# A change to a kernel

A Trainium2 kernel in Tile. Each change is traced through the code before it is run; then its result is given, and at the end why.

## The inputs

From the reference program:

~~~python
D_MODEL = 1024
BATCH = 1
SEQ = 512
DEPTH = 2
CHUNK = 64
Q_BLOCK = 128
EPS = 1e-6
ROPE_THETA = 10000.0
SB_HEAD_DIM = 64
SB_WIDTH = D_MODEL // 2
SB_HEADS = SB_WIDTH // SB_HEAD_DIM
DF_HEAD_DIM = 64
DF_WIDTH = D_MODEL - SB_WIDTH
DF_HEADS = DF_WIDTH // (2 * DF_HEAD_DIM)
MIX_WIDTH = SB_WIDTH + DF_WIDTH
PROJ_WIDTH = 3 * SB_WIDTH + 3 * DF_WIDTH
D_FF = 4 * D_MODEL
kernel_name = "hybrid_stickbreak_diffattn_sqrelu"
_drawn_inputs = setup_inputs
def setup_inputs(seed: int = 0) -> dict:
    key = jax.random.key(seed)
    ks = jax.random.split(key, 14)
    f32 = jnp.float32
    out_scale = (2.0 * DEPTH) ** -0.5
    x = jax.random.normal(ks[0], (BATCH, SEQ, D_MODEL), f32)
    w_in = jax.random.normal(ks[1], (DEPTH, D_MODEL, PROJ_WIDTH), f32) * D_MODEL ** -0.5
    w_o = jax.random.normal(ks[2], (DEPTH, MIX_WIDTH, D_MODEL), f32) * (MIX_WIDTH ** -0.5) * out_scale
    attn_norm = 1.0 + 0.02 * jax.random.normal(ks[3], (DEPTH, D_MODEL), f32)
    subln_norm = 1.0 + 0.02 * jax.random.normal(ks[4], (DEPTH, 2 * DF_HEAD_DIM), f32)
    lam_q1 = 0.1 * jax.random.normal(ks[5], (DEPTH, DF_HEAD_DIM), f32)
    lam_k1 = 0.1 * jax.random.normal(ks[6], (DEPTH, DF_HEAD_DIM), f32)
    lam_q2 = 0.1 * jax.random.normal(ks[7], (DEPTH, DF_HEAD_DIM), f32)
    lam_k2 = 0.1 * jax.random.normal(ks[8], (DEPTH, DF_HEAD_DIM), f32)
    mlp_norm = 1.0 + 0.02 * jax.random.normal(ks[9], (DEPTH, D_MODEL), f32)
    w_ff1 = jax.random.normal(ks[10], (DEPTH, D_MODEL, D_FF), f32) * D_MODEL ** -0.5
    w_ff2 = jax.random.normal(ks[11], (DEPTH, D_FF, D_MODEL), f32) * (D_FF ** -0.5) * out_scale
    final_norm = 1.0 + 0.02 * jax.random.normal(ks[12], (D_MODEL,), f32)
    return {"x": x, "w_in": w_in, "w_o": w_o, "attn_norm": attn_norm,
            "subln_norm": subln_norm, "lam_q1": lam_q1, "lam_k1": lam_k1,
            "lam_q2": lam_q2, "lam_k2": lam_k2, "mlp_norm": mlp_norm,
            "w_ff1": w_ff1, "w_ff2": w_ff2, "final_norm": final_norm}
def setup_inputs(seed=0):
    import zlib
    import numpy as np
    out = dict(_drawn_inputs(seed))
    spreads = {}
    factors = {'attn_norm': 4.3, 'subln_norm': 8.0, 'mlp_norm': 3.566, 'final_norm': 2.888}
    for name, (base, spread) in spreads.items():
        noise = np.random.default_rng([zlib.crc32(name.encode()), seed]).standard_normal(out[name].shape)
        drawn = base * np.exp(spread * noise) if base else spread * noise
        out[name] = __import__('jax').numpy.asarray(drawn.astype(out[name].dtype))
    for name, factor in factors.items():
        out[name] = (out[name] * factor).astype(out[name].dtype)
    return out
~~~

## The kernel

This version passes the check below. Parts that the changes do not touch are left out, as marked.

~~~python
import math
from contextlib import ExitStack
import concourse.bass as bass
import concourse.tile as tile
from concourse import mybir
from concourse.masks import make_identity
from concourse._compat import with_exitstack
F32 = mybir.dt.float32
F32R = mybir.dt.float32r
BF16 = mybir.dt.bfloat16
AF = mybir.ActivationFunctionType
ALU = mybir.AluOpType
AX = mybir.AxisListType
PSUM = bass.MemoryType.PSUM
P = 128
S = 512
D = 1024
L = 2
FF = 4096
KC = D // P
FC = FF // P
HC = FC // 2
# ... lines 23 to 30 stand in the diff
    units = []
    def qk(l, cq, ck, b):
        units.append(("p", l, cq + b * P))
        units.append(("p", l, ck + b * P))
    def vv(l, cb):
        for eh in range(2):
            for j in range(2):
                units.append(("v", l, cb + eh * 256, j))
    for l in range(L):
        for item in ORDER:
            if item[0] == "v":
                vv(l, DFV if item[1] == "d" else SBV)
            elif item[0] == "d":
                qk(l, DFQ, DFK, int(item[1]))
            else:
                qk(l, SBQ, SBK, int(item[1]))
        for half in (1, 0):
            for j in range(4):
                units.append(("o", l, half, j))
        for half in range(2):
            for f in range(HC):
                units.append(("1", l, half * HC + f))
# ... lines 53 to 90 stand in the diff
        i = self.used
        assert _UNITS[i][0] == kind
        self.used += 1
        self.do_split(i + 2)
        return self.tiles.pop(i)
@with_exitstack
def trunk(ctx, tc, xT, w, gains, lamv, cos, sin, out):
    nc = tc.nc
    cp = ctx.enter_context(tc.tile_pool(name="cp", bufs=1))
    wraw = ctx.enter_context(tc.tile_pool(name="wraw", bufs=3))
    wspl = ctx.enter_context(tc.tile_pool(name="wspl", bufs=2))
    ps = ctx.enter_context(tc.tile_pool(name="ps", bufs=2, space=PSUM))
    def bank(tag, name, bufs=2):
        return ps.tile([P, 512], F32, tag=tag, name=name, bufs=bufs)
    W = _Weights(nc, w, wraw, wspl)
# ... lines 106 to 115 stand in the diff
    nc.vector.memset(ones, 1.0)
    mhalf = cp.tile([P, 4], F32, tag="mhalf", name="mhalf")
    nc.vector.memset(mhalf, -0.5)
    edge = cp.tile([P, S], F32, tag="edge", name="edge")
    nc.gpsimd.memset(edge[:, 0:384], 0.0)
    nc.vector.tensor_copy(edge[:, 384:512], ident)
    ind = cp.tile([1, P], BF16, tag="ind", name="ind")
    nc.vector.memset(ind[:, 0:64], 1.0)
    nc.vector.memset(ind[:, 64:128], 0.0)
    neg = cp.tile([1, 64], BF16, tag="neg", name="neg")
# ... lines 126 to 155 stand in the diff
    sq = cp.tile([P, S], F32, tag="sq", name="sq")
    rcol = cp.tile([P, 4], F32, tag="rcol", name="rcol")
    rbc = cp.tile([P, S], F32, tag="rbc", name="rbc")
    ms = cp.tile([P, 4], F32, tag="ms", name="ms")
    chi = cp.tile([P, 4], F32R, tag="chi", name="chi")
    clo = cp.tile([P, 4], F32, tag="clo", name="clo")
    dg_hi = cp.tile([P, S], F32R, tag="dgh", name="dg_hi")
    dg_lo = cp.tile([P, S], F32R, tag="dgl", name="dg_lo")
    ones_r = cp.tile([P, P], F32R, tag="onesr", name="ones_r")
    nc.vector.memset(ones_r.bitcast(F32), 1.0)
    def split(hi, lo, src):
        nc.scalar.activation(hi, src, AF.Copy)
        nc.vector.tensor_tensor(out=lo, in0=src, in1=hi.bitcast(F32), op=ALU.subtract)
    def make_h(c, g):
        nc.scalar.activation(h_hi[:, c, :], x[:, c, :], AF.Copy, scale=g)
# ... lines 171 to 182 stand in the diff
            nc.tensor.matmul(pt[:, j : j + 1], src[:, j * P : (j + 1) * P], ones, start=True, stop=True)
        nc.vector.tensor_scalar(out=ms, in0=pt[:, 0:4], scalar1=inv_n, scalar2=EPS, op0=ALU.mult, op1=ALU.add)
        nc.gpsimd.tensor_tensor(out=col, in0=ms, in1=mhalf, op=ALU.pow)
        nc.vector.tensor_copy(chi, col)
        nc.vector.tensor_sub(clo, col, chi.bitcast(F32))
        idb = ident.unsqueeze(1).to_broadcast([P, 4, P])
        eng.tensor_mul(
            dg_hi.rearrange("p (j t) -> p j t", j=4), idb, chi.bitcast(F32).unsqueeze(2).to_broadcast([P, 4, P]))
        eng.tensor_mul(
            dg_lo.rearrange("p (j t) -> p j t", j=4), idb, clo.unsqueeze(2).to_broadcast([P, 4, P]))
    def rms_b(bc, name):
        pb = bank("t", "rb_" + name)
        nc.tensor.matmul(pb, ones_r, dg_hi, start=True, stop=False)
        nc.tensor.matmul(pb, ones_r, dg_lo, start=False, stop=True)
        nc.scalar.copy(bc, pb)
    def three(pt, a, b, first, last):
        ah, al = a
        bh, bl = b
        nc.tensor.matmul(pt, ah, bh, start=first, stop=False)
        nc.tensor.matmul(pt, ah, bl, start=False, stop=False)
        nc.tensor.matmul(pt, al, bh, start=False, stop=last)
    def hpair(c):
        return h_hi[:, c, :], h_lo[:, c, :]
    def wpair(u, c, n=P):
        return u[0][:, c * n : (c + 1) * n], u[1][:, c * n : (c + 1) * n]
    def block(name):
        pt = bank("mm", name, 3)
        u = W.next("p" if name[0] == "p" else "1")
        for c in range(KC):
# ... lines 212 to 217 stand in the diff
            a2 = actx.enter_context(tc.tile_pool(name=f"a2{l}", bufs=2))
            md_hi = ap_.tile([P, 4, S], F32R, tag="mdh", name=f"mdh{l}")
            md_lo = ap_.tile([P, 4, S], F32R, tag="mdl", name=f"mdl{l}")
            vs = ap_.tile([P, 4, 8, P], F32R, tag="vs", name=f"vs{l}")
            vd_hi = ap_.tile([P, 4, 512], F32R, tag="vdh", name=f"vdh{l}")
            vd_lo = ap_.tile([P, 4, 512], F32R, tag="vdl", name=f"vdl{l}")
            ms_hi, ms_lo = vd_hi, vd_lo
            zt = []
            for i in range(2):
                zh = ap_.tile([P, 512], F32R, tag=f"zh{i}", name=f"zh{l}_{i}")
                zl = ap_.tile([P, 512], F32R, tag=f"zl{i}", name=f"zl{l}_{i}")
                nc.gpsimd.memset(zh[:, 0:128].bitcast(F32), 0.0)
                nc.gpsimd.memset(zl[:, 0:128].bitcast(F32), 0.0)
                zt.append((zh, zl))
# ... lines 232 to 244 stand in the diff
                            c = 4 * j + cc
                            for tb in range(4):
                                hh = h_hi[:, c, tb * P : (tb + 1) * P]
                                hl = h_lo[:, c, tb * P : (tb + 1) * P]
# ... lines 249 to 282 stand in the diff
                    nc.scalar.activation(qa[0:64, :], t[0:64, :], AF.Copy, scale=SCALE)
                    nc.scalar.activation(qb[64:128, :], t[64:128, :], AF.Copy, scale=SCALE)
                    for lo, hi, src in ((qa[64:128, :], qa[0:64, :], t[0:64, :]),
                                        (qb[0:64, :], qb[64:128, :], t[64:128, :])):
                        nc.vector.scalar_tensor_tensor(
                            out=lo, in0=src, scalar=SCALE, in1=hi.bitcast(F32), op0=ALU.mult, op1=ALU.subtract)
                    return qa, qb
                ka = a2.tile([P, S], F32R, tag="ka", name="ka" + nm)
                kb = a2.tile([P, S], F32R, tag="kb", name="kb" + nm)
                kl = a2.tile([P, S], F32R, tag="kl", name="kl" + nm)
                nc.scalar.activation(ka[0:64, :], t[0:64, :], AF.Copy)
                nc.scalar.activation(kb[64:128, :], t[64:128, :], AF.Copy)
                for r0, hi in ((0, ka), (64, kb)):
                    nc.vector.tensor_tensor(
                        out=kl[r0 : r0 + 64, :], in0=t[r0 : r0 + 64, :], in1=hi[r0 : r0 + 64, :].bitcast(F32),
                        op=ALU.subtract)
                nc.scalar.activation(ka[64:128, :], t[0:64, :], AF.Copy)
                nc.scalar.activation(kb[0:64, :], t[64:128, :], AF.Copy)
                return ka, kb, kl
            def scores(pt, st, m, i, mask):
                wd = P * (i + 1)
                wp = max(wd, 256)
                q = st["q"][m]
                k = st["k"][m]
                kl = st["k"][2]
                rows = slice(64 * m, 64 * m + 64)
                qs = slice(i * P, (i + 1) * P)
                nc.tensor.matmul(pt[:, 0:wp], q[:, qs], k[:, 0:wp], start=True, stop=False)
                if mask:
                    nc.tensor.matmul(pt[:, wd - 64 : wd], ind, neg, start=False, stop=False)
# ... lines 313 to 327 stand in the diff
                    nc.gpsimd.memset(C[:, wd : wd + 1], 0.0)
                    nc.vector.tensor_tensor_scan(
                        out=C[:, 0:wd][:, ::-1], data0=keep[:, 0:wd][:, ::-1], data1=edge[:, S - wd : S][:, ::-1],
                        initial=0.0, op0=ALU.mult, op1=ALU.add)
                    nc.gpsimd.tensor_mul(sig[:, 0:wd], sig[:, 0:wd], C[:, 1 : wd + 1])
                    u["w"].append(sig)
# ... lines 334 to 340 stand in the diff
                    nm = f"{l}d{b}{i}"
                    sm = a2.tile([P, 6], F32, tag="sm", name="sm" + nm, bufs=4)
                    pr = []
# ... lines 344 to 350 stand in the diff
                            p[:, 0:wd], pt[:, 0:wd], AF.Exp, bias=sm[:, m : m + 1], accum_out=sm[:, 2 + m : 3 + m])
                        pr.append(p)
                    nc.vector.reciprocal(sm[:, 4:6], sm[:, 2:4])
                    nc.vector.tensor_mul(sm[:, 5:6], sm[:, 5:6], nlam[:, l : l + 1])
                    nc.gpsimd.tensor_mul(pr[0][:, 0:wd], pr[0][:, 0:wd], sm[:, 4:5].to_broadcast([P, wd]))
                    nc.vector.scalar_tensor_tensor(
                        out=pr[0][:, 0:wd], in0=pr[1][:, 0:wd], scalar=sm[:, 5:6], in1=pr[0][:, 0:wd],
                        op0=ALU.mult, op1=ALU.add)
                    u["w"].append(pr[0])
                    yield max(wd, 256) * 4 * MMC
            def s2(u):
                half = u["half"]
                nm = f"{l}{u['kind']}{u['b']}{u['m']}{half}"
                u["wT"] = {}
                for bk in range(half + 1):
                    zed = bk == half
                    pt = bank("t", f"T{nm}{bk}")
                    for kk in (1, 0):
                        kb = 2 * bk + kk
                        for qi in range(2):
                            if kb > 2 * half + qi:
                                continue
                            off = (1 - kk) * 256 + qi * P
                            nc.tensor.transpose(pt[:, off : off + P], u["w"][qi][:, kb * P : (kb + 1) * P], ident)
                    if zed:
                        zh, zl = zt[zn[0] % 2]
                        zn[0] += 1
                        a = 128
                    else:
                        zh = a2.tile([P, 512], F32R, tag="fh", name="fh" + nm, bufs=1)
                        zl = a2.tile([P, 512], F32R, tag="fl", name="fl" + nm, bufs=1)
                        a = 0
                    split(zh[:, a:512], zl[:, a:512], pt[:, a:512])
                    for kk in range(2):
                        u["wT"][2 * bk + kk] = (
                            zh[:, (1 - kk) * 256 : (2 - kk) * 256], zl[:, (1 - kk) * 256 : (2 - kk) * 256])
                yield (7 if half else 3) * 0.11
            heads = {}
            def s3(u):
                half, b, m, kind = u["half"], u["b"], u["m"], u["kind"]
                key = (kind, b, m)
                if half == 0:
                    heads[key] = bank("o", f"O{l}{kind}{b}{m}", 1)
                o = heads[key][:, half * 256 : half * 256 + 256]
                n = 2 * half + 2
                for kb in range(n):
                    wh, wl = u["wT"][kb]
                    if kind == "s":
                        v = vs[:, kb, 2 * b + m, :]
                        nc.tensor.matmul(o, v, wh, start=(kb == 0), stop=False)
                        nc.tensor.matmul(o, v, wl, start=False, stop=(kb == n - 1))
                    else:
                        three(o, (vd_hi[:, kb, b * P : (b + 1) * P], vd_lo[:, kb, b * P : (b + 1) * P]), (wh, wl),
                              kb == 0, kb == n - 1)
                if half == 1:
# ... lines 406 to 412 stand in the diff
                        nc.vector.tensor_add(mt[64 * m : 64 * m + 64, :], o[0:64, :], oc)
# ... lines 414 to 429 stand in the diff
                for half in range(2):
                    units.append({"kind": "d", "b": b, "m": 0, "half": half})
            for b in range(4):
# ... lines 433 to 442 stand in the diff
                    out=os_, in0=os_, scalar=gsub[:, l : l + 1], in1=rb, op0=ALU.mult, op1=ALU.mult)
                split(md_hi[:, b, :], md_lo[:, b, :], os_)
# ... lines 445 to 473 stand in the diff
                    for dd in range(2):
                        db = 2 * j + dd
                        pt = bank("mm", f"wo{l}{half}{db}", 3)
                        for e in range(4):
                            a = u[0][:, e * 256 + dd * P : e * 256 + dd * P + P]
                            b_ = u[1][:, e * 256 + dd * P : e * 256 + dd * P + P]
                            mh, ml = (md_hi, md_lo) if half else (ms_hi, ms_lo)
                            three(pt, (a, b_), (mh[:, e, :], ml[:, e, :]), e == 0, e == 3)
                            if e == 1:
                                yield 6 * 0.216
                        nc.vector.tensor_add(x[:, db, :], x[:, db, :], pt)
                        if half == 0:
                            make_h(db, gcol("mlp", l, db))
                            add_sq(db, db == 0)
                        yield 6 * 0.216
            def dense():
# ... lines 490 to 496 stand in the diff
            at = attn()
            done = spent = 0.0
# ... lines 499 to 504 stand in the diff
                        live = False
                    elif c == 0:
                        break
# ... lines 508 to 513 stand in the diff
            for _ in wo(0):
                pass
        with ExitStack() as fctx:
            fp = fctx.enter_context(tc.tile_pool(name=f"ff{l}", bufs=20))
            f2 = fctx.enter_context(tc.tile_pool(name=f"f2{l}", bufs=2))
            last = l == L - 1
            def evict_u(pt, half, f, us):
                t = f2.tile([P, S], F32, tag="t", name=f"ft{l}{half}{f}")
                uu = f2.tile([P, S], F32, tag="u", name=f"fu{l}{half}{f}")
                hi = fp.tile([P, S], F32R, tag="uh", name=f"uh{l}{half}{f}")
                lo = fp.tile([P, S], F32R, tag="ul", name=f"ul{l}{half}{f}")
                nc.vector.scalar_tensor_tensor(out=t, in0=pt, scalar=0.0, in1=rbc, op0=ALU.max, op1=ALU.mult)
                nc.scalar.activation(uu, t, AF.Square)
                split(hi, lo, uu)
                us.append((hi, lo))
            for half in range(2):
                us = []
                for f in range(HC):
                    step = 0
                    for pt in block(f"f{l}_{half}_{f}"):
                        if half == 0 and (f, step) == (0, 3):
                            rms_a(ssq, 1.0 / D, rcol, f"m{l}", nc.vector)
                        if half == 0 and (f, step) == (1, 1):
                            rms_b(rbc, f"m{l}")
                        step += 1
                    if half == 0 and f == 0:
                        first = pt
# ... lines 541 to 569 stand in the diff
            blk = w_in[l, 512 * u[3] : 512 * u[3] + 512, u[2] : u[2] + 256]
        elif kind == "p":
# ... lines 572 to 584 stand in the diff
    gains = np.concatenate([an.reshape(L * KC, P), mn.reshape(L * KC, P), fn.reshape(KC, P), sn], 0)
    lam = np.stack([np.asarray(inputs[k]) for k in ("lam_q1", "lam_k1", "lam_q2", "lam_k2")], 1)
    inv = (1.0 / (np.float32(10000.0) ** (np.arange(0, 64, 2, dtype=np.float32) / np.float32(64)))).astype(np.float32)
    ang = (np.arange(S, dtype=np.float32)[None, :] * inv[:, None]).astype(np.float64)
    cs, sn_ = np.cos(ang).astype(np.float32), np.sin(ang).astype(np.float32)
    return {
        "xT": xT,
        "w": wu,
        "gains": np.ascontiguousarray(gains.T),
        "lamv": np.ascontiguousarray(lam.reshape(-1)),
        "cos": np.concatenate([cs] * 4, 0),
        "sin": np.concatenate([-sn_, sn_] * 2, 0),
    }
def kernel(**inputs):
# ... lines 599 to 606 left out
    for name, a in laid.items():
        arrays[f"in_{name}"] = a
        args.append(nc.dram_tensor(f"in_{name}", a.shape, _mybir.dt.from_np(a.dtype), kind="ExternalInput").ap())
    args.append(nc.dram_tensor("out_xT", (KC, P, S), F32, kind="ExternalOutput").ap())
# ... lines 611 to 615 left out
~~~

## The check

Each version is built for the chip and then run in the instruction-level simulator with its race detector on. The run must end, and the outputs must be finite and agree with the reference within bounds. A version can fail by a data race, a semaphore race, a deadlock, NaN or inf, wrong values, a read of memory that it has not written, or a refusal by the build. The simulator fills memory that was never written with NaN and refuses most reads of bytes that still belong to an earlier tile. Tile gives a tile its slot at its first write; tiles of one tag take their slots in the order in which the code first writes them, while other ready work may be reordered; a deadlock over slots is found when the kernel is built.

## Change 1, to the kernel above

~~~diff
--- before.py
+++ after.py
@@ -23,8 +23,12 @@
 EPS = 1e-6
 SCALE = 0.125
 NEG = -1.0e30
+END = 2
 MMC = 0.000422
 ORDER = ("vd", "d0", "d1", "d2", "vs", "d3", "s0", "s1", "s2", "s3")
+LAG2, LAG3, KSB = 2, 3, 7
+MTB = 1
+DLY_R, DLY_D, DLY_S = 3.5, 3.0, 3.5
 LEAD, TAIL, ATT, DENSE = 20.0, 2.0, 54.0, 145.0
 SBQ, SBK, SBV, DFQ, DFK, DFV = (i * 512 for i in range(6))
 def _unit_list():
@@ -53,38 +57,51 @@
             for db in range(KC):
                 for s in range(2):
                     units.append(("2", l, half, db, s))
+            if (l, half) == (L - 1, 1):
+                for f in range(FC - END, FC):
+                    units.append(("e", l, f))
     return units
 _UNITS = _unit_list()
+def _ff2_rows(u):
+    n = HC - END if (u[1], u[2]) == (L - 1, 1) else HC
+    a = u[2] * HC + u[4] * (n // 2)
+    return a, a + n // 2
 class _Weights:
     def __init__(self, nc, dram, rawp, splp):
         self.nc, self.dram, self.rawp, self.splp = nc, dram, rawp, splp
         self.loaded = self.split = self.used = 0
         self.raw, self.tiles = {}, {}
         self.depth = 3
+    def parts(self, i):
+        u = _UNITS[i]
+        if u[0] == "2":
+            a, b = _ff2_rows(u)
+            return [(0, (b - a) * P)]
+        return [(0, 1024)]
     def load(self, n):
         while self.loaded < min(n, len(_UNITS)):
             i = self.loaded
             t = self.rawp.tile([P, 1024], F32, tag="raw", name=f"raw{i}")
-            if i < 2:
-                self.nc.sync.dma_start(t[:, 0:512], self.dram[i][:, 0:512])
-                self.nc.sync.dma_start(t[:, 512:1024], self.dram[i][:, 512:1024])
-            else:
-                self.nc.sync.dma_start(t, self.dram[i])
+            for a, b in self.parts(i):
+                self.nc.sync.dma_start(t[:, a:b], self.dram[i][:, a:b])
             self.raw[i] = t
             self.loaded += 1
+    def split_part(self, i, a, b):
+        nc = self.nc
+        if i not in self.tiles:
+            hi = self.splp.tile([P, 1024], F32R, tag="whi", name=f"whi{i}")
+            lo = self.splp.tile([P, 1024], F32R, tag="wlo", name=f"wlo{i}")
+            self.tiles[i] = (hi, lo)
+        hi, lo = self.tiles[i]
+        raw = self.raw[i]
+        nc.scalar.activation(hi[:, a:b], raw[:, a:b], AF.Copy)
+        nc.vector.tensor_tensor(out=lo[:, a:b], in0=raw[:, a:b], in1=hi[:, a:b].bitcast(F32), op=ALU.subtract)
     def do_split(self, n):
-        nc = self.nc
         while self.split < min(n, len(_UNITS)):
             i = self.split
             self.load(i + 1)
-            hi = self.splp.tile([P, 1024], F32R, tag="whi", name=f"whi{i}")
-            lo = self.splp.tile([P, 1024], F32R, tag="wlo", name=f"wlo{i}")
-            raw = self.raw.pop(i)
-            parts = ((0, 512), (512, 1024)) if i < 2 else ((0, 1024),)
-            for a, b in parts:
-                nc.scalar.activation(hi[:, a:b], raw[:, a:b], AF.Copy)
-                nc.vector.tensor_tensor(out=lo[:, a:b], in0=raw[:, a:b], in1=hi[:, a:b].bitcast(F32), op=ALU.subtract)
-            self.tiles[i] = (hi, lo)
+            for a, b in self.parts(i):
+                self.split_part(i, a, b)
             self.split += 1
             self.load(i + self.depth)
     def next(self, kind):
@@ -106,10 +123,13 @@
     x = cp.tile([P, KC, S], F32, tag="x", name="x")
     g_all = cp.tile([P, 42], F32, tag="g", name="g_all")
     nc.scalar.dma_start(g_all, gains)
-    nc.scalar.dma_start(x[:, 0, :], xT[0])
-    W.load(1)
-    for c in range(1, KC):
-        nc.scalar.dma_start(x[:, c, :], xT[c])
+    raws = [wraw.tile([P, 1024], F32, tag="raw", name=f"raw{i}") for i in range(2)]
+    for c in range(KC):
+        i, a = c // 4, (c % 4) * 256
+        nc.sync.dma_start(x[:, c, :], xT[c])
+        nc.sync.dma_start(raws[i][:, a : a + 256], w[i][:, a : a + 256])
+    W.raw = dict(enumerate(raws))
+    W.loaded = 2
     ident = cp.tile([P, P], F32, tag="ident", name="ident")
     make_identity(nc, ident)
     ones = cp.tile([P, 1], F32, tag="ones", name="ones")
@@ -126,30 +146,11 @@
     nc.vector.memset(neg, NEG)
     cos_t = cp.tile([P, S], F32, tag="cos", name="cos_t")
     sin_t = cp.tile([P, S], F32, tag="sin", name="sin_t")
-    nc.gpsimd.dma_start(cos_t, cos)
-    nc.gpsimd.dma_start(sin_t, sin)
     def gcol(which, l, c):
         i = {"attn": l * 8, "mlp": 16 + l * 8, "final": 32, "sub": 40 + l}[which] + c
         return g_all[:, i : i + 1]
     nlam = cp.tile([P, L], F32, tag="nlam", name="nlam")
     gsub = cp.tile([P, L], F32, tag="gsub", name="gsub")
-    with tc.tile_pool(name="lamp", bufs=1) as lp:
-        lam_in = lp.tile([P, L * 4 * 64], F32, tag="lamin", name="lam_in")
-        nc.gpsimd.dma_start(lam_in, lamv.partition_broadcast(P))
-        lam4 = lam_in.rearrange("p (l j d) -> p l j d", l=L, j=4)
-        lam_pr = lp.tile([P, L, 2, 64], F32, tag="lampr", name="lam_pr")
-        lam_sm = lp.tile([P, L, 2], F32, tag="lamsm", name="lam_sm")
-        lam_ex = lp.tile([P, L, 2], F32, tag="lamex", name="lam_ex")
-        for l in range(L):
-            for m in range(2):
-                nc.vector.tensor_mul(lam_pr[:, l, m, :], lam4[:, l, 2 * m, :], lam4[:, l, 2 * m + 1, :])
-                nc.vector.tensor_reduce(out=lam_sm[:, l, m : m + 1], in_=lam_pr[:, l, m, :], axis=AX.X, op=ALU.add)
-        nc.scalar.activation(lam_ex.rearrange("p l m -> p (l m)"), lam_sm.rearrange("p l m -> p (l m)"), AF.Exp)
-        for l in range(L):
-            li = 0.8 - 0.6 * math.exp(-0.3 * l)
-            nc.vector.tensor_sub(nlam[:, l : l + 1], lam_ex[:, l, 1:2], lam_ex[:, l, 0:1])
-            nc.vector.tensor_scalar_add(nlam[:, l : l + 1], nlam[:, l : l + 1], -li)
-            nc.vector.tensor_scalar_mul(gsub[:, l : l + 1], gcol("sub", l, 0), 1.0 - li)
     h_hi = cp.tile([P, KC, S], F32R, tag="h_hi", name="h_hi")
     h_lo = cp.tile([P, KC, S], F32R, tag="h_lo", name="h_lo")
     ssq = cp.tile([P, S], F32, tag="ssq", name="ssq")
@@ -171,12 +172,12 @@
         nc.vector.scalar_tensor_tensor(
             out=h_lo[:, c, :], in0=x[:, c, :], scalar=g, in1=h_hi[:, c, :].bitcast(F32),
             op0=ALU.mult, op1=ALU.subtract)
-    def add_sq(c, first):
+    def add_sq(c, first, eng=nc.gpsimd):
         if first:
             nc.scalar.activation(ssq, x[:, c, :], AF.Square)
         else:
             nc.scalar.activation(sq, x[:, c, :], AF.Square)
-            nc.gpsimd.tensor_tensor(out=ssq, in0=ssq, in1=sq, op=ALU.add)
+            eng.tensor_tensor(out=ssq, in0=ssq, in1=sq, op=ALU.add)
     def rms_a(src, inv_n, col, name, eng):
         pt = bank("t", "rs_" + name)
         for j in range(4):
@@ -212,6 +213,61 @@
             three(pt, wpair(u, c), hpair(c), c == 0, c == KC - 1)
             if c % 2 == 1:
                 yield pt if c == KC - 1 else None
+    def constants(a2):
+        nc.sync.dma_start(cos_t, cos)
+        nc.sync.dma_start(sin_t, sin)
+        lam_in = a2.tile([P, L * 4 * 64], F32, tag="t", name="lam_in", bufs=3)
+        nc.sync.dma_start(lam_in, lamv.partition_broadcast(P))
+        lam4 = lam_in.rearrange("p (l j d) -> p l j d", l=L, j=4)
+        lam_pr = a2.tile([P, L, 2, 128], F32, tag="t", name="lam_pr", bufs=3)[:, :, :, 0:64]
+        lam_sm = cp.tile([P, L, 2], F32, tag="lamsm", name="lam_sm")
+        lam_ex = cp.tile([P, L, 2], F32, tag="lamex", name="lam_ex")
+        for l in range(L):
+            for m in range(2):
+                nc.vector.tensor_mul(lam_pr[:, l, m, :], lam4[:, l, 2 * m, :], lam4[:, l, 2 * m + 1, :])
+                nc.vector.tensor_reduce(out=lam_sm[:, l, m : m + 1], in_=lam_pr[:, l, m, :], axis=AX.X, op=ALU.add)
+        nc.scalar.activation(lam_ex.rearrange("p l m -> p (l m)"), lam_sm.rearrange("p l m -> p (l m)"), AF.Exp)
+        for l in range(L):
+            li = 0.8 - 0.6 * math.exp(-0.3 * l)
+            nc.vector.tensor_sub(nlam[:, l : l + 1], lam_ex[:, l, 1:2], lam_ex[:, l, 0:1])
+            nc.vector.tensor_scalar_add(nlam[:, l : l + 1], nlam[:, l : l + 1], -li)
+            nc.vector.tensor_scalar_mul(gsub[:, l : l + 1], gcol("sub", l, 0), 1.0 - li)
+    def finale(us, pool):
+        ws = [W.next("e") for _ in range(END)]
+        for t in range(2):
+            tk = slice(256 * t, 256 * t + 256)
+            for db in range(KC):
+                pt = bank("mm", f"fe{t}{db}", 3)[:, 0:256]
+                for f in range(END):
+                    three(pt, wpair(ws[f], db), [r[:, tk] for r in us[f]], f == 0, f == END - 1)
+                nc.vector.tensor_add(x[:, db, tk], x[:, db, tk], pt)
+                if db == 0:
+                    nc.scalar.activation(ssq[:, tk], x[:, db, tk], AF.Square)
+                else:
+                    nc.scalar.activation(sq[:, tk], x[:, db, tk], AF.Square)
+                    nc.vector.tensor_add(ssq[:, tk], ssq[:, tk], sq[:, tk])
+                nc.scalar.activation(x[:, db, tk], x[:, db, tk], AF.Copy, scale=gcol("final", 0, db))
+        for t in range(2):
+            tk = slice(256 * t, 256 * t + 256)
+            pt = bank("t", f"rs_f{t}")
+            for j in range(2):
+                sl = slice(256 * t + j * P, 256 * t + j * P + P)
+                nc.tensor.matmul(pt[:, j : j + 1], ssq[:, sl], ones, start=True, stop=True)
+            m = pool.tile([P, 2], F32, tag="fm", name=f"fm{t}")
+            r = pool.tile([P, 2], F32, tag="fr", name=f"fr{t}")
+            nc.vector.tensor_scalar(out=m, in0=pt[:, 0:2], scalar1=1.0 / D, scalar2=EPS, op0=ALU.mult, op1=ALU.add)
+            nc.gpsimd.tensor_tensor(out=r, in0=m, in1=mhalf[:, 0:2], op=ALU.pow)
+            pb = bank("s", f"rb_f{t}")
+            for j in range(2):
+                nc.tensor.matmul(
+                    pb[:, j * P : (j + 1) * P], r[:, j : j + 1].to_broadcast([P, P]), ident, start=True, stop=True)
+            nc.scalar.copy(rbc[:, tk], pb[:, 0:256])
+            for c in range(0, KC, 2):
+                y = pool.tile([P, 2, 256], F32, tag="y", name=f"y{t}{c}", bufs=4)
+                for k in range(2):
+                    eng = nc.gpsimd if (c, k) in ((0, 1), (4, 0), (6, 1)) else nc.vector
+                    eng.tensor_mul(y[:, k, :], x[:, c + k, tk], rbc[:, tk])
+                nc.sync.dma_start(out[c : c + 2, :, tk].rearrange("c p t -> p c t"), y)
     for l in range(L):
         with ExitStack() as actx:
             ap_ = actx.enter_context(tc.tile_pool(name=f"at{l}", bufs=1))
@@ -232,13 +288,29 @@
             zn = [0]
             if l == 0:
                 for c in range(KC):
+                    W.split_part(c // 4, (c % 4) * 256, (c % 4) * 256 + 256)
                     make_h(c, gcol("attn", 0, c))
-                    add_sq(c, c == 0)
-                    if c == 0:
-                        W.do_split(1)
+                W.split = 2
+                W.load(3)
+                for c in range(KC):
+                    add_sq(c, c == 0, nc.vector)
+                constants(a2)
+            def vevict(kind, eh, pv):
+                for tb in range(4):
+                    r = rcol[:, tb : tb + 1]
+                    src = pv[tb // 2][:, (tb % 2) * 256 : (tb % 2) * 256 + 256]
+                    if kind == "d":
+                        hi, lo = (t[:, tb, eh * 256 : eh * 256 + 256] for t in (vd_hi, vd_lo))
+                    else:
+                        hi, lo = (vs[:, tb, eh * 4 : eh * 4 + 4, a : a + 64] for a in (0, 64))
+                        src = src.rearrange("p (h e) -> p h e", h=4)
+                    nc.scalar.activation(hi, src, AF.Copy, scale=r)
+                    nc.vector.scalar_tensor_tensor(
+                        out=lo, in0=src, scalar=r, in1=hi.bitcast(F32), op0=ALU.mult, op1=ALU.subtract)
             def vproj(kind, norm):
                 for eh in range(2):
-                    pv = [bank("mm", f"pv{l}{kind}{eh}{i}", 3) for i in range(2)]
+                    tags = (("mm", 3), ("s", 2) if norm and eh else ("mm", 3))
+                    pv = [bank(t, f"pv{l}{kind}{eh}{i}", n) for i, (t, n) in enumerate(tags)]
                     for j in range(2):
                         u = W.next("v")
                         for cc in range(4):
@@ -249,34 +321,40 @@
                                 o = pv[tb // 2][:, (tb % 2) * 256 : (tb % 2) * 256 + 256]
                                 three(o, (hh, hl), wpair(u, cc, 256), c == 0 and tb % 2 == 0, c == KC - 1 and tb % 2 == 1)
                             yield 12 * 0.108
-                        if norm and eh == 0 and j == 1:
-                            rms_a(ssq, 1.0 / D, rcol, f"a{l}", nc.vector)
-                    if norm and eh == 1:
+                            if norm and eh == 1 and c == 2:
+                                rms_a(ssq, 1.0 / D, rcol, f"a{l}", nc.vector)
+                                vevict(kind, 0, old)
+                    if norm and eh == 0:
+                        old = pv
+                        continue
+                    if norm:
                         rms_b(rbc, f"a{l}")
-                    for tb in range(4):
-                        r = rcol[:, tb : tb + 1]
-                        src = pv[tb // 2][:, (tb % 2) * 256 : (tb % 2) * 256 + 256]
-                        if kind == "d":
-                            hi, lo = (t[:, tb, eh * 256 : eh * 256 + 256] for t in (vd_hi, vd_lo))
-                        else:
-                            hi, lo = (vs[:, tb, eh * 4 : eh * 4 + 4, a : a + 64] for a in (0, 64))
-                            src = src.rearrange("p (h e) -> p h e", h=4)
-                        nc.scalar.activation(hi, src, AF.Copy, scale=r)
-                        nc.vector.scalar_tensor_tensor(
-                            out=lo, in0=src, scalar=r, in1=hi.bitcast(F32), op0=ALU.mult, op1=ALU.subtract)
+                    vevict(kind, eh, pv)
             stacks = {}
             def evict_qk(pt, kind, b, which):
                 nm = f"{l}{kind}{b}{which}"
-                t = a2.tile([P, S], F32, tag="t", name="t" + nm)
+                t = a2.tile([P, S], F32, tag="t", name="t" + nm, bufs=3)
                 nc.vector.tensor_mul(t, pt, rbc)
-                if kind == "d":
-                    sw = a2.tile([P, S], F32, tag="sw", name="sw" + nm, bufs=1)
-                    for a in (0, 64):
-                        nc.sync.dma_start(sw[a : a + 32, :], t[a + 32 : a + 64, :])
-                        nc.sync.dma_start(sw[a + 32 : a + 64, :], t[a : a + 32, :])
-                    nc.gpsimd.tensor_mul(t, t, cos_t)
+                if kind == "s":
+                    stacks[(kind, b, which)] = stack(t, nm, which)
+                    if which == "k":
+                        ready[(kind, b)] = clock[0] + DLY_S
+                    return
+                sw = a2.tile([P, S], F32, tag="sw", name="sw" + nm, bufs=1)
+                tc_ = a2.tile([P, S], F32, tag="t", name="c" + nm, bufs=3)
+                for a in (0, 64):
+                    nc.sync.dma_start(sw[a : a + 32, :], t[a + 32 : a + 64, :])
+                    nc.sync.dma_start(sw[a + 32 : a + 64, :], t[a : a + 32, :])
+                nc.gpsimd.tensor_mul(tc_, t, cos_t)
+                def rest():
                     nc.gpsimd.tensor_mul(sw, sw, sin_t)
-                    nc.vector.tensor_add(t, t, sw)
+                    nc.vector.tensor_add(tc_, tc_, sw)
+                    stacks[(kind, b, which)] = stack(tc_, nm, which)
+                    if which == "k":
+                        ready[(kind, b)] = clock[0] + DLY_D
+                later.append((clock[0] + DLY_R, rest))
+            later = []
+            def stack(t, nm, which):
                 if which == "q":
                     qa = a2.tile([P, S], F32R, tag="qa", name="qa" + nm)
                     qb = a2.tile([P, S], F32R, tag="qb", name="qb" + nm)
@@ -313,15 +391,15 @@
                 nc.tensor.matmul(pt[:, 0:wp], q[rows, qs], kl[rows, 0:wp], start=False, stop=True)
             def s1_sb(u):
                 b, m, half = u["b"], u["m"], u["half"]
-                st = stacks[("s", b)]
+                st = {w: stacks[("s", b, w)] for w in "qk"}
                 u["w"] = []
                 for i in (2 * half, 2 * half + 1):
                     wd = P * (i + 1)
                     nm = f"{l}s{b}{m}{i}"
                     pt = bank("s", "S" + nm)
                     scores(pt, st, m, i, False)
-                    keep = a2.tile([P, S], F32, tag="ks", name="keep" + nm, bufs=5)
-                    sig = a2.tile([P, S], F32, tag="ks", name="sig" + nm, bufs=5)
+                    keep = a2.tile([P, S], F32, tag="ks", name="keep" + nm, bufs=KSB)
+                    sig = a2.tile([P, S], F32, tag="ks", name="sig" + nm, bufs=KSB)
                     C = a2.tile([P, S + 1], F32, tag="C", name="C" + nm)
                     nc.scalar.activation(keep[:, 0:wd], pt[:, 0:wd], AF.Sigmoid, scale=-1.0)
                     nc.scalar.activation(sig[:, 0:wd], pt[:, 0:wd], AF.Sigmoid)
@@ -334,7 +412,7 @@
                     yield max(wd, 256) * 2 * MMC
             def s1_df(u):
                 b, half = u["b"], u["half"]
-                st = stacks[("d", b)]
+                st = {w: stacks[("d", b, w)] for w in "qk"}
                 u["w"] = []
                 for i in (2 * half, 2 * half + 1):
                     wd = P * (i + 1)
@@ -344,7 +422,7 @@
                     for m in range(2):
                         pt = bank("s", f"S{nm}{m}")
                         scores(pt, st, m, i, True)
-                        p = a2.tile([P, S], F32, tag="ks", name=f"p{nm}{m}", bufs=5)
+                        p = a2.tile([P, S], F32, tag="ks", name=f"p{nm}{m}", bufs=KSB)
                         nc.vector.tensor_reduce(
                             out=sm[:, m : m + 1], in_=pt[:, 0:wd], axis=AX.X, op=ALU.max, negate=True)
                         nc.scalar.activation(
@@ -406,7 +484,7 @@
                     o = heads.pop(key)
                     if kind == "s":
                         if m == 0:
-                            heads[("mt", b)] = a2.tile([P, S], F32, tag="mt", name=f"mt{l}{b}")
+                            heads[("mt", b)] = a2.tile([P, S], F32, tag="mt", name=f"mt{l}{b}", bufs=MTB)
                         mt = heads[("mt", b)]
                         oc = a2.tile([64, S], F32, tag="oc", name=f"oc{l}{b}{m}")
                         nc.scalar.copy(oc, o[64:128, :])
@@ -414,16 +492,12 @@
                         if m == 1:
                             split(ms_hi[:, b, :], ms_lo[:, b, :], mt)
                     else:
-                        os_ = a2.tile([P, S], F32, tag="mt", name=f"os{l}{b}")
+                        os_ = a2.tile([P, S], F32, tag="mt", name=f"os{l}{b}", bufs=MTB)
                         sqo = a2.tile([P, S], F32, tag="oc", name=f"sqo{l}{b}")
                         nc.scalar.activation(sqo, o, AF.Square)
                         nc.scalar.copy(os_, o)
                         rc = a2.tile([P, 4], F32, tag="rc", name=f"rc{l}{b}")
-                        yield n * 256 * 3 * MMC
-                        rms_a(sqo, 1.0 / P, rc, f"d{l}{b}", nc.gpsimd)
-                        late.append((b, os_))
-                        yield 0.3
-                        return
+                        late.append((b, os_, sqo, rc))
                 yield n * 256 * (2 if kind == "s" else 3) * MMC
             units = []
             for b in range(4):
@@ -433,10 +507,17 @@
                 for m in range(2):
                     for half in range(2):
                         units.append({"kind": "s", "b": b, "m": m, "half": half})
-            ready = set()
+            ready = {}
+            clock = [0.0]
+            def ok(key):
+                return ready.get(key, 1e9) <= clock[0]
             late = []
+            def start_norm():
+                b, os_, sqo, rc = late[0]
+                rms_a(sqo, 1.0 / P, rc, f"d{l}{b}", nc.gpsimd)
+                return 0.43
             def finish():
-                b, os_ = late.pop(0)
+                b, os_, _, _ = late.pop(0)
                 rb = a2.tile([P, S], F32, tag="oc", name=f"rb{l}{b}")
                 rms_b(rb, f"d{l}{b}")
                 nc.vector.scalar_tensor_tensor(
@@ -445,29 +526,30 @@
                 return 0.43
             def attn():
                 n = len(units)
-                for i in range(n + 2):
-                    fin = bool(late)
+                stage = 0
+                for i in range(n + LAG3):
+                    stage = stage + 1 if late else 0
                     if i < n:
                         u = units[i]
-                        while (u["kind"], u["b"]) not in ready:
+                        while not ok((u["kind"], u["b"])):
                             yield 0
                         yield from (s1_sb if u["kind"] == "s" else s1_df)(u)
-                    if 0 <= i - 1 < n:
-                        yield from s2(units[i - 1])
-                    if fin:
+                    if stage == 1:
+                        yield start_norm()
+                    if 0 <= i - LAG2 < n:
+                        yield from s2(units[i - LAG2])
+                    if stage == 2:
                         yield finish()
-                    if 0 <= i - 2 < n:
-                        while "v" + units[i - 2]["kind"] not in ready:
+                        stage = 0
+                    if 0 <= i - LAG3 < n:
+                        while not ok("v" + units[i - LAG3]["kind"]):
                             yield 0
-                        yield from s3(units[i - 2])
+                        yield from s3(units[i - LAG3])
             def qk(kind, b):
-                st = {}
                 for which in ("q", "k"):
                     for pt in block(f"p{l}{kind}{b}{which}"):
                         yield 6 * 0.216
-                    st[which] = evict_qk(pt, kind, b, which)
-                stacks[(kind, b)] = st
-                ready.add((kind, b))
+                    evict_qk(pt, kind, b, which)
             def wo(half):
                 for j in range(4):
                     u = W.next("o")
@@ -490,7 +572,7 @@
                 for item in ORDER:
                     if item[0] == "v":
                         yield from vproj(item[1], item[1] == "d")
-                        ready.add(item)
+                        ready[item] = clock[0] + 1.5
                     else:
                         yield from qk(item[0], int(item[1]))
                 yield from wo(1)
@@ -499,6 +581,9 @@
             live = True
             for cost in dense():
                 done += cost
+                clock[0] = done + spent
+                while later and later[0][0] <= clock[0]:
+                    later.pop(0)[1]()
                 while live and done - LEAD > 0 and spent < ATT * (done - LEAD) / (DENSE - LEAD - TAIL):
                     c = next(at, None)
                     if c is None:
@@ -508,6 +593,7 @@
                     else:
                         spent += c
             left = 0.0
+            clock[0] = 1e8
             for c in at:
                 left += c
             print("attn", l, "dense", done, "spent", spent, "left", left)
@@ -541,29 +627,25 @@
                         continue
                     for pt, f in ([(first, 0), (pt, 1)] if (half, f) == (0, 1) else [(pt, f)]):
                         evict_u(pt, half, f, us)
+                fin = last and half == 1
+                n = HC - END if fin else HC
                 for db in range(KC):
                     pt = bank("mm", f"f2_{l}{half}{db}", 3)
                     for s in range(2):
                         u = W.next("2")
-                        for f in range(8):
-                            three(pt, wpair(u, f), us[s * 8 + f], s == 0 and f == 0, s == 1 and f == 7)
+                        for f in range(n // 2):
+                            g = s * (n // 2) + f
+                            three(pt, wpair(u, f), us[g], g == 0, g == n - 1)
                     nc.vector.tensor_add(x[:, db, :], x[:, db, :], pt)
-                    if half == 1:
-                        if not last:
-                            make_h(db, gcol("attn", l + 1, db))
+                    if half == 1 and not last:
+                        make_h(db, gcol("attn", l + 1, db))
                         add_sq(db, db == 0)
-            if last:
-                rms_a(ssq, 1.0 / D, rcol, "fin", nc.vector)
-                rms_b(rbc, "fin")
-                for c in range(KC):
-                    y = f2.tile([P, S], F32, tag="y", name=f"y{c}", bufs=4)
-                    nc.vector.scalar_tensor_tensor(
-                        out=y, in0=x[:, c, :], scalar=gcol("final", 0, c), in1=rbc, op0=ALU.mult, op1=ALU.mult)
-                    nc.sync.dma_start(out[c], y)
+                if fin:
+                    finale(us[n:], f2)
 def _layout(inputs):
     import numpy as np
     w_in, w_o, w1, w2 = (np.asarray(inputs[k]) for k in ("w_in", "w_o", "w_ff1", "w_ff2"))
-    wu = np.empty((len(_UNITS), P, 1024), np.float32)
+    wu = np.zeros((len(_UNITS), P, 1024), np.float32)
     for i, u in enumerate(_UNITS):
         kind, l = u[0], u[1]
         if kind == "v":
@@ -572,13 +654,16 @@
             blk = w_in[l, :, u[2] : u[2] + P]
         elif kind == "o":
             blk = w_o[l, 512 * u[2] : 512 * u[2] + 512, 256 * u[3] : 256 * u[3] + 256]
+        elif kind == "e":
+            blk = w2[l, u[2] * P : u[2] * P + P]
         elif kind == "1":
             blk = w1[l, :, P * u[2] : P * u[2] + P]
         else:
-            r = (u[2] * HC + u[4] * 8) * P
-            blk = w2[l, r : r + 1024, P * u[3] : P * u[3] + P]
+            a, b = _ff2_rows(u)
+            blk = w2[l, a * P : b * P, P * u[3] : P * u[3] + P]
         n = blk.shape[1]
-        wu[i] = blk.reshape(-1, P, n).transpose(1, 0, 2).reshape(P, 1024)
+        m = blk.size // P
+        wu[i, :, :m] = blk.reshape(-1, P, n).transpose(1, 0, 2).reshape(P, m)
     x = np.asarray(inputs["x"])
     xT = np.ascontiguousarray(x.reshape(S, KC, P).transpose(1, 2, 0))
     an, mn, fn, sn = (np.asarray(inputs[k]) for k in ("attn_norm", "mlp_norm", "final_norm", "subln_norm"))
~~~

### Trace

1. Hunks in order.
 - Constants: `END`, `LAG2`, `LAG3`, `KSB`, `MTB`, `DLY_*`.
 - `_unit_list` appends two "e" units; `_ff2_rows`, `parts` and `split_part` shorten the last "2" units.
 - The x and raw0/raw1 loads interleave on the sync queue.
 - The lambda and rope constants move to `constants(a2)`, `lam_in` and `lam_pr` under tag "t".
 - `add_sq` takes `eng`.
 - `finale` replaces the final norm (banks "mm", "t", "s"; tiles fm, fr, y).
 - `vproj` delays its first eviction and takes an "s" bank.
 - `evict_qk` defers rope; "t" has 3 slots.
 - "ks" goes from 5 to 7 slots, "mt" from 2 to 1.
 - The `attn` lags become 2 and 3; the norm splits into `start_norm` and `finish`.
 - `_layout` follows the new units.

2. Start. `raws` holds two of three raw slots. For c=0..7, `raws[i][:, a : a + 256]` has i=c//4 and a=0,256,512,768, so each raw is filled. `split_part(c // 4, ...)` reads the same columns and makes whi/wlo 0 and 1, filling both weight slots. Then `W.split = 2` and `W.load(3)`. Does the counter logic stay aligned? `next` for unit 0 calls `do_split(2)`, which does nothing. `next` for unit 1 calls `do_split(3)`, splitting unit 2 into unit 0's slot after unit 0's matmuls were written, then loads 3 and 4. It does.

3. Constants. `lam_in` is 512 fp32, 2048 bytes; `lam_pr` is 2·2·128·4 = 2048 bytes, sliced to 64. Both fit the "t" slot. The multiply writes every `lam_pr` element the reduction reads, and the lambda DMA precedes it. `nlam` and `gsub` are written before any attention step; cos and sin are loaded before any rope multiply.

4. `vproj` with norm. PSUM holds mm 3, s 2, t 2, o 1: eight banks. For eh=0 two "mm" banks are kept as `old`; eh=1 takes the third plus one "s". At c==2, `rms_a` writes `rcol` and `vevict(kind, 0, old)` reads it. No attention unit is ready then, so "s" is free. The two 256-column halves of one bank use start only at c==0, tb even; the other half finds cleared bits and overwrites, as the Trainium skill says of matmuls after a `first_mm`. `rms_b` fills `rbc` before `evict_qk` reads it.

5. Rope. A d-block's q writes t and tc_, and queues `rest` at +3.5. The k block costs 4·1.296 = 5.18, so its third yield reaches 3.89 and `rest` is written before k's eviction. "sw" with one slot is thus free in code order. At most t, tc_ and one later tile want three slots. d3's last `rest` runs during s0. `ready` is set with k, when q's stack already exists.

6. Are seven "ks" slots enough for `LAG2 = 2`? When unit i does its second row block, units i-2 and i-1 hold 2 each, unit i holds its first result, and two new tiles are needed: 4+1+2 = 7. Exactly enough. `s2(units[i - LAG2])` comes after and frees two, so the next trip fits too.

7. wT. Unit k goes through s2 at trip k+2 and s3 at k+3. "fh/fl" with one slot are used by odd units only: unit 1 is written at trip 3, read at 4; unit 3 is written at 5. The two `zt` pairs alternate, with one unit outstanding at each s2. That closes.

8. Does "mt" with one slot block? Unit 1 writes os_ at trip 4. Trip 5 has stage 1, `start_norm`. Trip 6 has stage 2, and `finish` precedes s3 of unit 3, which writes the next os_. The last d unit, 7, writes at trip 10 and finishes at 12, ahead of s3 of unit 9, which takes mt for s0. Unit 11 splits mt at 14; the next is unit 13 at 16. In "oc", sqo (trip 4), rb (6), next sqo (6) also fit two. No other `rms_a` overwrites dg between the stages.

9. Could `wo(1)` be written before md is complete? Dense cost reaches about 124.4 at `wo(1)`; the spent target there is 54·104.4/123 = 45.8. Trip 12 waits for s1, whose k evicts at about 103.7, plus 3.5. Attention work through trip 12 is about 29, so trip 12 is traced before 124.4.

10. SBUF, bytes per partition.
 - cp: large tiles 66944 (x 16384, h 32768, the rest 17792), small ones 512 at 32-byte rounding.
 - raw 12288, weights 16384: running total 96128.
 - at pool: 16384+16384+16384+8192 = 57344, giving 153472.
 - a2: stacks 20480, t 6144, sw 2048, ks 14336, C 4160, fh/fl 4096, mt 2048, oc 4096, sm/rc 192 = 57600.
 - Total 211072 against about 208 KiB = 212992.
 Rounding each tile to 128 bytes adds about 1792, giving 212864, about at the limit. Thin, but at 32-byte rounding inside the stated limit. The MLP pools (81920 + 16384 plus small) are smaller.

11. `finale`. The last half uses n=14: g runs 0..6 and 7..13; rows a = 16+7s; loads and splits cover 896 columns and `wpair` stops at 896. `us[14:]` pairs with the "e" rows 30 and 31. `next` for e0 splits e1 into the retired slot, so both live in two slots. `_layout` gives m=896 and m=1024 correctly.

12. Final values. Each x chunk gets its last add, then Square into ssq or sq, then gain scaling in place. ssq therefore sees the unscaled x. `m` and `r` are [P,2]; GpSimd's pow reads SBUF only. The matmul with stationary r broadcast and moving ident gives r[n] on every partition: the needed row broadcast. The stationary's zero step is an ordinary free-dimension step; the Trainium skill does not say it is forbidden. y is [P,2,256], both k halves written, and the output DMA's shapes match; eight DMAs cover out.

13. Weighing. No unwritten read, ordering hole or slot cycle was found. The riskiest accesses are the seven-slot "ks" tag, closed by `s2(units[i - LAG2])` freeing two each trip, and the SBUF total, which fits narrowly. The residual risk is a build refusal over space. The forecast is a pass.

Verdict before the run: it passes the check (chance of passing: 80 in 100).

### Result

The version passed the check.

## Why change 1 passed

A near version was refused by the build:

~~~text
AssertionError: In a pool, same tags must have the same bufs, align_bytes and offset, but bufs 3 != 2 or align_bytes 32 != 32 or offset None != None for t
  line 577, in trunk: for cost in dense():
  line 572, in dense: yield from qk(item[0], int(item[1]))
  line 547, in qk: evict_qk(pt, kind, b, which)
  line 335, in evict_qk: t = a2.tile([P, S], F32, tag="t", name="t" + nm, bufs=3)
~~~

From that version to this one (the hunks that bear on the fault; 7 others are left out):

~~~diff
--- before.py
+++ after.py
@@ -216,8 +217,8 @@
         nc.sync.dma_start(cos_t, cos)
         nc.sync.dma_start(sin_t, sin)
-        lam_in = a2.tile([P, L * 4 * 64], F32, tag="t", name="lam_in")
+        lam_in = a2.tile([P, L * 4 * 64], F32, tag="t", name="lam_in", bufs=3)
         nc.sync.dma_start(lam_in, lamv.partition_broadcast(P))
         lam4 = lam_in.rearrange("p (l j d) -> p l j d", l=L, j=4)
-        lam_pr = a2.tile([P, L, 2, 128], F32, tag="t", name="lam_pr")[:, :, :, 0:64]
+        lam_pr = a2.tile([P, L, 2, 128], F32, tag="t", name="lam_pr", bufs=3)[:, :, :, 0:64]
         lam_sm = cp.tile([P, L, 2], F32, tag="lamsm", name="lam_sm")
         lam_ex = cp.tile([P, L, 2], F32, tag="lamex", name="lam_ex")
~~~

The change could most easily have broken on the slot count of tag "t" in pool `a2`, opened with `bufs=2`. `constants(a2)` makes the first two tiles of that tag, before any `evict_qk`. `evict_qk` now asks `tag="t", name="t" + nm, bufs=3`, and `tc_` asks for 3 as well. The message states the rule: in one pool, equal tags must have equal bufs. In the near version `lam_in` and `lam_pr` gave no bufs and so took the pool's 2; the first `evict_qk` then failed with "bufs 3 != 2". Here both carry `bufs=3`, so all four requests agree. The near version stopped in building, so its other differences show nothing by run.

The tag "t" of the `f2` pool and of the PSUM pool are separate pools. In the PSUM pool `vproj` asks `("mm", 3)` and `("s", 2)`, which match `bank`'s other uses; "mt" takes `MTB` at both sites.

Lifetimes hold too: seven "ks" slots cover 2+2+1+2 live tiles before `s2(units[i - LAG2])`. In the trip where `stage == 2`, `finish()` comes before the next `os_` write, so one "mt" slot suffices.

The trace in hindsight. The forecast was right. Steps 6 to 8 closed the slot lifetimes and step 10 the space: 96128 + 57344 + 57600 = 211072, below about 208 KiB. Step 3 tested only size ("Both fit the "t" slot") and left out the equal-bufs rule that the near version broke; it states nothing false.

Step 9, "about 29", is low: through trip 12 the printed yields give about 30.7 (25.1 for the four d blocks with norms, 2.8 + 1.4 + 1.3 for the s units). That is still below 45.8, so its end stands.

The result settles step 12's doubt over the zero-step stationary operand for this build and simulator, and step 10's over space. Neither was run on a chip.

To carry over. When a change raises `bufs` at one request for a tag, or puts new tiles under an existing tag, list every request for that tag in the same pool, defaults included, and check that the counts are equal before counting live slots.
